# A change to a kernel

A Trainium2 kernel in Tile. Each change is traced through the code before it is run; then its result is given, and at the end why.

## The inputs

From the reference program:

~~~python
D_MODEL = 1024
BATCH = 1
SEQ = 256
DEPTH = 2
GRID_W = 64
CTX_LEN = 256
EPS = 1e-6
N_BRANCH = 3
M_HEADS = 4
M_DH = 128
M_WIDTH = M_HEADS * M_DH
M_CHUNK = 128
M_CONV = 3
M_FGATE_BIAS_LO = 3.0
M_FGATE_BIAS_HI = 6.0
A_HEADS = 8
A_NOPE = 64
A_ROPE = 32
A_VDIM = 64
A_QRANK = 384
A_KVRANK = 256
A_WIDTH = A_HEADS * A_VDIM
ATT_SCALE = (A_NOPE + A_ROPE) ** -0.5
Q_BLOCK = 128
ROPE_THETA = 10000.0
G_GROUPS = 4
G_CHUNK = 128
G_WIDTH = 512
G_DG = G_WIDTH // G_GROUPS
N_GROUPS = 4
EXP_PER_GROUP = 4
N_EXPERTS = N_GROUPS * EXP_PER_GROUP
TOP_K = 2
D_EXPERT = 512
IN_SPLIT = (M_WIDTH, M_WIDTH, M_WIDTH, M_WIDTH, 4 * M_HEADS, A_QRANK, A_KVRANK, A_ROPE,
            G_WIDTH, G_WIDTH, D_MODEL, D_MODEL, D_MODEL)
D_IN = sum(IN_SPLIT)
kernel_name = 'hybrid_mlstm_mla_gmlp_hmoe_diffusion_block'
~~~

The reference program's inputs, by name, type and shape:

~~~text
x: float32 [1, 256, 1024]
c: float32 [1, 1024]
ctx: float32 [1, 256, 1024]
c_ctx: float32 [1024]
w_ada: float32 [2, 1024, 6144]
b_ada: float32 [2, 6144]
norm1: float32 [2, 1024]
norm2: float32 [2, 1024]
final_norm: float32 [1024]
w_in: float32 [2, 1024, 6832]
m_conv: float32 [2, 3, 1024]
m_gate_b: float32 [2, 16]
m_norm: float32 [2, 512]
a_qnorm: float32 [2, 384]
a_wuq: float32 [2, 384, 768]
a_kvnorm: float32 [2, 256]
a_wukv: float32 [2, 256, 1024]
g_ws: float32 [2, 4, 128, 128]
g_bs: float32 [2, 4, 128]
g_vnorm: float32 [2, 512]
w_pa: float32 [2, 512, 1024]
w_pb: float32 [2, 512, 1024]
w_pc: float32 [2, 512, 1024]
w_out: float32 [2, 1024, 1024]
r_group: float32 [2, 1024, 4]
r_group_b: float32 [2, 4]
r_expert: float32 [2, 1024, 16]
r_expert_b: float32 [2, 16]
e_w1: float32 [2, 16, 1024, 512]
e_w3: float32 [2, 16, 1024, 512]
e_w2: float32 [2, 16, 512, 1024]
~~~

## The kernel

This version passes the check below. Parts that the changes do not touch are left out, as marked.

~~~python
from contextlib import ExitStack
import numpy as np
import concourse.bass as bass
import concourse.tile as tile
from concourse import mybir
from concourse.bass import ds
from concourse.masks import make_identity
from concourse._compat import with_exitstack
F32 = mybir.dt.float32
F32R = mybir.dt.float32r
BF16 = mybir.dt.bfloat16
I32 = mybir.dt.int32
AF = mybir.ActivationFunctionType
ALU = mybir.AluOpType
AX = mybir.AxisListType
PSUM = bass.MemoryType.PSUM
DRAM = bass.MemoryType.DRAM
P = 128
D = 1024
KT = 8
TC = 256
T = 512
EPS = 1e-6
NE = 16
DE = 512
NH = 4
AH = 8
ASC = 96 ** -0.5
BIG = float(2 ** 20)
SEGS = ((0, 0, TC), (1, TC, T))
C_BADA, C_N1, C_N2, C_CONV, C_QN, C_KVN, C_MN, C_GVN, C_MGB, C_FN, NVEC = 0, 48, 56, 64, 88, 91, 93, 97, 101, 102, 110
O_MQ, O_MK, O_MV, O_MO, O_MG, O_AQ, O_AKV, O_AKR, O_GU, O_GV, O_BRA, O_BRB, O_BRC = (
    0, 512, 1024, 1536, 2048, 2064, 2448, 2704, 2736, 3248, 3760, 4784, 5808)
PRE0 = 20
POOL0 = 0
POST0 = 24
PRE1 = 16
FIRST0 = ["b2"]*4+["a"]*2+["h"]*8+["w"]*2+["wa"]*2+["e2"]*2+["t2"]*4
RING0 = ["h"]*8+["w"]*2+["wa"]*2
FIRST1 = []
RING1 = ["h", "a", "h", "h", "w", "wa"]
YSPLIT = 32
START0 = 18
WHO = "1212101210121222"
TAGS = dict(a=9, w=2, wa=2, wh=2, wl=2, h=8, t2=4, e1=2, e2=2, cz=2, b2=6, ad=1)
SMALL = dict(r8=2, rt=2, gkr=1, mx=4, ars=2, ge=2, dn=2, oh=9, A=2, eq=2, eqm=2, tb=2)
class Ctx:
    def t(self, shape, dt, tag, name=None):
        return self.sb.tile(shape, dt, name=name or tag, tag=tag, bufs=TAGS[tag])
    def s(self, shape, dt, tag, name=None):
        return self.sp.tile(shape, dt, name=name or tag, tag=tag, bufs=SMALL.get(tag, 1))
    def mm(self):
        return self.pm.tile([P, 512], F32, name="mm", tag="mm")
    def bank(self, shape, name):
        return self.ps.tile(shape, F32, name=name, tag="sm")
def mm3(nc, ps, lh, ll, rh, rl, first, last):
    nc.tensor.matmul(ps, lh, rh, start=first, stop=False)
    nc.tensor.matmul(ps, lh, rl, start=False, stop=False)
    nc.tensor.matmul(ps, ll, rh, start=False, stop=last)
ROWS = dict(a=4, b2=1, cz=1, t2=1, e2=1)
def unit_rows(tag):
    return ROWS.get(tag, 2)
def split_from(g, hi, lo, src, eng=None):
    g.nc.scalar.activation(hi, src, AF.Copy)
    (eng or g.nc.vector).tensor_tensor(lo, src, hi.bitcast(F32), op=ALU.subtract)
class Pipe:
    def __init__(self, g, tags, look, hl_tags):
        self.g, self.tags, self.look, self.hl_tags = g, tags, look, hl_tags
        self.units, self.items, self.raws, self.ready = [], [], [], []
        self.pos = self.hl_i = self.pool = 0
    def add(self, key, parts, kt, nk, kind=""):
        tag = self.tags(len(self.units))
        nk = min(unit_rows(tag), nk)
        u = len(self.units)
        self.units.append((tag, [p[kt * P:(kt + nk) * P] for p in parts], nk))
        step = 2 if kind != "raw" else nk
        for o in range(0, nk, step):
            self.items.append((key, kt + o, min(step, nk - o), u, o, kind))
        return nk
    def add_matrix(self, key, parts, K, kind=""):
        kt = 0
        while kt < K:
            kt += self.add(key, parts, kt, K - kt, kind)
    def load(self, n):
        g = self.g
        while len(self.raws) < min(n, len(self.units)):
            tag, parts, nk = self.units[len(self.raws)]
            raw = g.t([P, unit_rows(tag), 512], F32, tag, "wraw")
            off = 0
            for src in parts:
                w = src.shape[-1]
                g.nc.sync.dma_start(raw[:, 0:nk, off:off + w], src.rearrange("(k p) f -> p k f", p=P))
                off += w
            self.raws.append((raw, off))
    def fill(self, n):
        g = self.g
        while len(self.ready) < min(n, len(self.items)):
            _, _, nk, u, o, kind = self.items[len(self.ready)]
            self.load(u + 1)
            raw, w = self.raws[u]
            if kind == "raw":
                self.ready.append(raw)
                continue
            if self.hl_tags[self.hl_i % len(self.hl_tags)] == "a":
                t = g.t([P, 2, 2, 512], F32R, "a", "whl")
                hi, lo = t[:, 0], t[:, 1]
            else:
                hi, lo = g.t([P, 2, 512], F32R, "wh", "whi"), g.t([P, 2, 512], F32R, "wl", "wlo")
            self.hl_i += 1
            if kind == "kv":
                for kk in range(nk):
                    split_from(g, hi[:, kk, :].rearrange("p (s h c) -> p h s c", s=2, c=64),
                               lo[:, kk, :].rearrange("p (s h c) -> p h s c", s=2, c=64),
                               raw[:, o + kk, :].rearrange("p (h s c) -> p h s c", s=2, c=64))
            else:
                eng = g.nc.gpsimd if self.pool and self.hl_i % self.pool == 0 else None
                split_from(g, hi[:, 0:nk, 0:w], lo[:, 0:nk, 0:w], raw[:, o:o + nk, 0:w], eng)
            self.ready.append((hi, lo))
    def peek(self):
        return self.items[self.pos][0]
    def next(self, key):
        self.fill(self.pos + 1 + self.look)
        k, kt, nk = self.items[self.pos][0:3]
        assert k == key, (k, key)
        r = self.ready[self.pos]
        self.ready[self.pos] = None
        self.pos += 1
        return kt, nk, r
    def matrix(self, key, K):
        kt = 0
        while kt < K:
            k0, nk, r = self.next(key)
            assert k0 == kt
            yield kt, nk, r
            kt += nk
            if self.g.ticking:
                tick(self.g)
            early(self.g)
def sweep(nk, n, last):
    return [(kk, c) for c in range(n) for kk in range(nk)] if last else [(kk, c) for kk in range(nk) for c in range(n)]
def fm_group(g, key, K, nch, rhs, ncols, evac):
    ps = [g.mm() for _ in range(nch)]
    for kt, nk, (hi, lo) in g.pipe.matrix(key, K):
        for kk, c in sweep(nk, nch, kt + nk == K):
            k = kt + kk
            rh, rl = rhs(k, c)
            cs = slice(c * P, (c + 1) * P)
            mm3(g.nc, ps[c][:, 0:ncols[c]], hi[:, kk, cs], lo[:, kk, cs], rh, rl, k == 0, k == K - 1)
    for c in range(nch):
        evac(c, ps[c][:, 0:ncols[c]])
def tm_group(g, key, K, tiles, lhs, evac):
    ps = [g.mm() for _ in tiles]
    for kt, nk, (hi, lo) in g.pipe.matrix(key, K):
        for kk, i in sweep(nk, len(tiles), kt + nk == K):
            k = kt + kk
            lh, ll = lhs(k, tiles[i])
            mm3(g.nc, ps[i], lh, ll, hi[:, kk, :], lo[:, kk, :], k == 0, k == K - 1)
    for i, t in enumerate(tiles):
        evac(t, ps[i])
def ada_load(g, l, gi, tag):
    n = 1 if tag == "a" else 2
    res = []
    for kp in range(n):
        raw = g.t([P, KT // n, 256], F32, tag, "adw")
        kr = D // n
        g.nc.sync.dma_start(raw, g.w_ada[l][kp * kr:(kp + 1) * kr, gi * 256:(gi + 1) * 256].rearrange("(k p) f -> p k f", p=P))
        res += [raw[:, kk, :] for kk in range(KT // n)]
    return res
class Ada:
    def __init__(self, g, l, pieces):
        self.g, self.l, self.pieces, self.n = g, l, pieces, 0
    def step(self, raws=None):
        g = self.g
        nc, l, n = g.nc, self.l, len(self.pieces)
        j = self.n
        if raws is None:
            raws = ada_load(g, l, self.pieces[j], "wa")
        if j == 0:
            self.ps = g.bank([P, 256], "adps")
        for k in range(KT):
            r = 32 * (k % 4)
            nc.tensor.matmul(self.ps[r:r + 32, :], g.sc62[:, k, 30 - 2 * j:62 - 2 * j], raws[k],
                             start=(j == 0 and k < 4), stop=(j == n - 1 and k >= 4))
        self.n += 1
        if self.n < n:
            return
        ev = g.t([P, 256], F32, "ad")
        nc.scalar.activation(ev, self.ps, AF.Copy)
        po = g.bank([P, 2, 32], "adpo")
# ... lines 190 to 202 left out
def tick(g, n=1):
    for _ in range(n):
        if g.pending:
            b = g.pending[0]
            b.step()
            if b.n == len(b.pieces):
                g.pending.pop(0)
def early(g):
    if g.first:
        g.first.pop(0)()
def norm_rstd(g, xcols, width, dim):
# ... lines 214 to 218 left out
    for i in range(n):
        sq = g.t([P, 512], F32, "t2", "sq")
        if i % 2 == 0:
            nc.scalar.activation(sq[:, 0:width], xcols[i], AF.Square)
# ... lines 223 to 225 left out
        nc.tensor.matmul(ss[r:r + 32, 0:width], g.ones[:, 0:32], sq[:, 0:width], start=(i < 4), stop=(i + 4 >= n))
    sp = g.t([P, 512], F32, "t2", "sp")
    nc.vector.tensor_copy(sp[0:32 * ng, 0:width], ss[0:32 * ng, 0:width])
    pt = g.bank([P, 4], "sst")
# ... lines 230 to 238 left out
def modulation(g, l, which, A):
    nc = g.nc
    sh, sc, nv = (0, 8, C_N1) if which == 1 else (24, 32, C_N2)
    def scale(k, n):
        nc.vector.scalar_tensor_tensor(A[:, k:k + n, :], g.ada[l][:, sc + k:sc + k + n, :], 1.0,
                                       g.vec[l][:, nv + k:nv + k + n, None].to_broadcast([P, n, 2]), op0=ALU.add, op1=ALU.mult)
    return A, lambda k, s: g.ada[l][:, sh + k, s:s + 1], scale
def norm_mixer(g, l):
    nc = g.nc
    rr, _ = norm_rstd(g, [g.xT[:, k, :] for k in range(KT)], T, D)
    A, B, scale = modulation(g, l, 1, g.s([P, KT, 2], F32, "A"))
    def chunk(k):
        if k % 2 == 0:
            scale(k, 2)
        u = g.t([P, 512], F32, "t2", "u")
        for s, a, b in SEGS:
            nc.vector.scalar_tensor_tensor(u[:, a:b], g.xT[:, k, a:b], A[:, k, s:s + 1], rr[:, a:b], op0=ALU.mult, op1=ALU.mult)
            nc.scalar.activation(g.h[k][:, 0, a:b], u[:, a:b], AF.Identity, bias=B(k, s))
            nc.vector.scalar_tensor_tensor(g.h[k][:, 1, a:b], u[:, a:b], B(k, s), g.h[k][:, 0, a:b].bitcast(F32),
                                           op0=ALU.add, op1=ALU.subtract)
    return chunk
def h_cols(g, k, a, b):
    return g.h[k][:, 0, a:b], g.h[k][:, 1, a:b]
R_LO, R_HI = slice(64, 96), slice(96, 128)
def rotate(g, dst, src):
    nc = g.nc
    t1 = g.s([P, 256], F32, "rt")
    nc.vector.tensor_tensor(t1[R_LO, :], src[R_LO, :], g.rope[R_LO, 0, :], op=ALU.mult)
    t2 = g.s([P, 256], F32, "rt")
    nc.vector.tensor_tensor(t2[R_LO, :], src[R_HI, :], g.rope[R_HI, 1, :], op=ALU.mult)
    nc.vector.tensor_tensor(dst, t1[R_LO, :], t2[R_LO, :], op=ALU.add)
def attention_proj(g, l):
    nc = g.nc
# ... lines 272 to 276 left out
    def ev1(c, ps):
        if c < 3:
            nc.scalar.activation(aqr[:, c, 0:wq], ps, AF.Copy)
        else:
            nc.vector.tensor_copy(g.gkr, ps)
# ... lines 282 to 286 left out
    def normed(raw, rr, n, width, col):
        hi = g.t([P, n, 512], F32R, "a", "nhi")
        lo = g.t([P, n, 512], F32R, "a", "nlo")
        for c in range(n):
            u = g.t([P, 512], F32, "t2", "u")
            nc.vector.scalar_tensor_tensor(u[:, 0:width], raw[:, c, 0:width], g.vec[l][:, col + c:col + c + 1],
                                           rr[:, 0:width], op0=ALU.mult, op1=ALU.mult)
            split_from(g, hi[:, c, 0:width], lo[:, c, 0:width], u[:, 0:width])
        return hi, lo
    rr, _ = norm_rstd(g, [aqr[:, c, 0:wq] for c in range(3)], wq, 384)
    qh, ql = normed(aqr, rr, 3, wq, C_QN)
    rr, _ = norm_rstd(g, [akr[:, c, :] for c in range(2)], T, 256)
# ... lines 299 to 309 left out
        def evq(c, ps, gi=gi):
            dst = qT(gi * 4 + c)
            lc = TC - q0
            if lc:
                nc.scalar.activation(dst[0:96, 0:lc], ps[0:96, 0:lc], AF.Copy)
            nc.scalar.activation(dst[0:64, lc:wq], ps[0:64, lc:wq], AF.Copy)
            rotate(g, dst[R_LO, lc:wq], ps[:, lc:wq])
# ... lines 317 to 323 left out
        _, _, (hi, lo) = g.pipe.next(("ukv", gi))
# ... lines 325 to 341 left out
def attention(g, l, qT, kT, va):
# ... lines 343 to 346 left out
    for qt in range(q0, 4):
# ... lines 348 to 351 left out
        for h in range(AH):
# ... lines 353 to 362 left out
            for j in range(nk):
                nc.tensor.transpose(pt[:, j, :], pr[:, j * P:(j + 1) * P], g.ident)
            pts = g.t([P, 4, P], F32, "e2", "pts")
            if h % 2:
                nc.vector.tensor_copy(pts[:, 0:nk, :], pt[:, 0:nk, :])
# ... lines 368 to 382 left out
def mlstm_gates(g, l):
# ... lines 384 to 395 left out
    nc.scalar.activation(e, gS[:, :, :, 4:8], AF.Abs)
    e2 = g.s([P, 4, 2, 4], F32, "ge", "ge2")
    nc.scalar.activation(e2, e, AF.Exp, scale=-1.0)
    e3 = g.s([P, 4, 2, 4], F32, "ge", "ge3")
    nc.scalar.activation(e3, e2, AF.Ln, bias=1.0)
    lf = g.s([P, 4, 2, 4], F32, "lf")
    nc.vector.scalar_tensor_tensor(lf.rearrange("p a b c -> p (a b) c"),
# ... lines 403 to 424 left out
    be = g.s([8, 4], F32, "be")
# ... lines 426 to 447 left out
    M = g.s([P, 4, 2, 4], F32, "M")
# ... lines 449 to 468 left out
    def evac(c, ps):
        col = C_CONV + which * 4 + c
        wt = lambda tap: g.vec[l][:, col + 8 * tap:col + 8 * tap + 1]
        z = y[:, c, lo_t:T]
        nc.scalar.activation(z, ps, AF.Copy, scale=wt(1))
        for s, x0, x1 in segs:
            x0, x1 = x0 - lo_t, x1 - lo_t
            nc.vector.scalar_tensor_tensor(z[:, x0 + 1:x1], ps[:, x0:x1 - 1], wt(0), z[:, x0 + 1:x1], op0=ALU.mult, op1=ALU.add)
            nc.vector.scalar_tensor_tensor(z[:, x0:x1 - 1], ps[:, x0 + 1:x1], wt(2), z[:, x0:x1 - 1], op0=ALU.mult, op1=ALU.add)
# ... lines 478 to 502 left out
def mlstm(g, l, gates, qc, kc, ktok, v1):
# ... lines 504 to 507 left out
    ST = {}
# ... lines 509 to 511 left out
    for j in range(4):
        for d in range(2):
# ... lines 514 to 516 left out
            if j < 3:
                kw = g.t([P, NH, 129], F32, "b2", "kw")
                nc.vector.tensor_tensor(kw, v1[:, t], ee[:, 2, j, d, :, None].to_broadcast([P, NH, 129]), op=ALU.mult)
                Cn = g.t([P, NH, 129], F32, "b2", "C")
                for hp in range(2):
                    pc = g.bank([P, 2, 129], "pc")
# ... lines 523 to 531 left out
            if need_out:
# ... lines 533 to 543 left out
                W = g.t([P, NH, P], F32, "e1", "W")
                for h in range(NH):
                    last = nc.scalar.activation(W[:, h, :], pw[:, h, :], AF.Exp, bias=a_[:, j, d, h:h + 1])
                PT = g.t([P, NH, P], F32, "e1", "PT")
                nc.vector.tensor_tensor(PT, ST[t], W, op=ALU.mult)
                nd = g.t([P, NH, 129], F32, "b2", "nd")
                for hp in range(2):
                    hsl = slice(hp * 2, hp * 2 + 2)
# ... lines 552 to 570 left out
                else:
                    hb = g.t([P, NH, P], F32, "e2", "hb")
                    nc.vector.tensor_tensor(hb, nd[:, :, 0:128], dn[:, :, None].to_broadcast([P, NH, P]), op=ALU.mult)
                    nc.vector.tensor_tensor(hs[:, t], hs[:, t], hb, op=ALU.add)
# ... lines 575 to 577 left out
def out_tiles(l):
    return range(4) if l == 0 else range(2, 4)
def gate_proj(g, l):
    nc = g.nc
    w = g.w_in[l]
    tiles = out_tiles(l)
    lo_t = tiles[0] * P
    res = []
    for off in (O_MO, O_GV):
        dst = g.t([P, 4, 512], F32, "a", "gp")
        tm_group(g, ("gp", off), KT, tiles, lambda k, t: h_cols(g, k, t * P, (t + 1) * P),
                 lambda t, ps, dst=dst: nc.scalar.activation(dst[:, t, :], ps, AF.Copy))
        res.append(dst)
    gu = g.t([P, 4, 512], F32, "a", "gu")
    fm_group(g, "gu", KT, 4, lambda k, c: h_cols(g, k, lo_t, T), [T - lo_t] * 4,
             lambda c, ps: nc.scalar.activation(gu[:, c, lo_t:T], ps, AF.Copy))
    return res[0], res[1], gu
def group_rstd(g, src, tiles, tag):
    nc = g.nc
    ms = g.s([P, 4, 4], F32, tag)
    for t in tiles:
        sq = g.t([P, 4, P], F32, "t2", "sqg")
        v = src(t)
        nc.vector.tensor_tensor(sq, v, v, op=ALU.mult)
        nc.vector.tensor_reduce(ms[:, t, :], sq, axis=AX.X, op=ALU.add)
    sl = ms[:, tiles[0]:tiles[-1] + 1, :]
    nc.scalar.activation(sl, sl, AF.Sqrt, scale=1.0 / P, bias=g.eps)
    nc.vector.reciprocal(sl, sl)
    return ms
def gmlp(g, l, gv, gu, after):
    nc = g.nc
    tiles = out_tiles(l)
    lo_t = tiles[0] * P
    gws = g.t([P, 4, P], F32, "t2", "gws")
    nc.gpsimd.dma_start(gws, g.gws_d[l])
    gbs = g.t([P, 4, P], F32, "t2", "gbs")
    nc.gpsimd.dma_start(gbs, g.gbs_d[l:l + 1].to_broadcast([P, 4, P]))
    with g.tc.issue_after(after.ins):
# ... lines 616 to 620 left out
    for t in tiles:
# ... lines 622 to 624 left out
        for c in range(4):
            nc.tensor.matmul(ps[:, c, :], v[:, c, :], gws[:, c, :], start=True, stop=True)
        y = g.t([P, 4, P], F32, "t2", "yg")
        ts_ = slice(t * P, (t + 1) * P)
        for c in range(4):
# ... lines 630 to 632 left out
def mlstm_out(g, l, hs, smo, after):
    nc = g.nc
    tiles = out_tiles(l)
# ... lines 636 to 639 left out
    for t in tiles:
        y = g.t([P, NH, P], F32, "t2", "ym")
        nc.vector.tensor_tensor(y, hs[:, t], ms[:, t, :, None].to_broadcast([P, NH, P]), op=ALU.mult)
        nc.vector.tensor_tensor(y, y, smo[:, t, :].rearrange("p (h c) -> p h c", c=P), op=ALU.mult)
# ... lines 644 to 649 left out
def branch(g, l, off, yx, y, mode, yHL=None):
# ... lines 651 to 657 left out
    for half in range(2):
        sg = [None] * 4
        def ev(c, ps):
            sg[c] = g.t([P, 512], F32, "b2", "sg")
            nc.scalar.activation(sg[c][:, 0:wd], ps, AF.Sigmoid)
        o = off + half * 512
        fm_group(g, ("br", o), KT, 4, lambda k, c: h_cols(g, k, lo_t, T), [wd] * 4, ev)
        def ev2(c, ps, half=half):
            dst = y[half][:, c, 0:wd]
            if mode == 0:
                nc.vector.tensor_tensor(dst, ps, sg[c][:, 0:wd], op=ALU.mult)
            else:
                t = g.t([P, 512], F32, "cz", "bt")
                nc.vector.tensor_tensor(t[:, 0:wd], ps, sg[c][:, 0:wd], op=ALU.mult)
                if mode == 1:
                    nc.vector.tensor_tensor(dst, dst, t[:, 0:wd], op=ALU.add)
                else:
                    nc.vector.tensor_tensor(t[:, 0:wd], dst, t[:, 0:wd], op=ALU.add)
                    split_from(g, yHL[half][0][:, c, 0:wd], yHL[half][1][:, c, 0:wd], t[:, 0:wd])
# ... lines 677 to 692 left out
def mixer(g, l):
    nc = g.nc
    seq = mixer_seq(g, l)
    if l == 0:
        g.pipe = Pipe(g, lambda i: ("w", "wa")[i % 2] if i < START0 else "w", 1, ["w"])
        for m in seq:
            g.pipe.add_matrix(*m)
        raws = {}
        for i in range(4):
            for gi in (i, 4 + i):
                raws[gi] = ada_load(g, 0, gi, "a")
            g.pipe.load(i + 1)
    else:
        g.pipe = Pipe(g, lambda i: ("w", "wa")[i % 2], 1, ["w"])
        for m in seq:
            g.pipe.add_matrix(*m)
        g.pipe.load(1)
    g.h = [g.t([P, 2, T], F32R, "h") for _ in range(KT)]
    chunk = norm_mixer(g, l)
    if l == 0:
        def pair(i):
            b = Ada(g, 0, (i, 4 + i))
            for gi in b.pieces:
                b.step(raws[gi])
            chunk(2 * i)
            chunk(2 * i + 1)
# ... lines 719 to 748 left out
        def ev(c, ps, half=half):
            j = half * 4 + c
            for s, x0, x1 in segs:
                nc.vector.scalar_tensor_tensor(g.xT[:, j, x0:x1], ps[:, x0 - lo_t:x1 - lo_t], g.ada[l][:, 16 + j, s:s + 1],
                                               g.xT[:, j, x0:x1], op0=ALU.mult, op1=ALU.add)
# ... lines 754 to 757 left out
def first_argmax(g, o, v, vmax, shape, tag):
    nc = g.nc
    n = len(shape) - 2
    e = g.s([P, 4] + shape[2:], F32, tag)[:, 0:shape[1]]
    w4 = g.w4[:, None, :] if n == 1 else g.w4[:, None, None, :]
    nc.vector.tensor_tensor(e, v, vmax.to_broadcast(shape), op=ALU.is_equal)
    nc.vector.tensor_tensor(e, e, w4.to_broadcast(shape), op=ALU.mult)
    m = g.s([P, 4] + shape[2:-1] + [1], F32, tag + "m")[:, 0:shape[1]]
    nc.vector.tensor_reduce(m, e, axis=AX.X, op=ALU.max)
    nc.vector.tensor_tensor(o, e, m.to_broadcast(shape), op=ALU.is_equal)
def router_prep(g, l):
    nc = g.nc
    segs = SEGS if l == 0 else SEGS[1:]
    rw = g.t([P, KT, 32], F32, "b2", "rw")
    nc.gpsimd.dma_start(rw, g.rw_d[l])
    A, B, scale = modulation(g, l, 2, g.cp.tile([P, KT, 2], F32, name="A2", tag="A2"))
    scale(0, KT)
    rwa = g.t([P, 2, KT, 32], F32, "b2", "rwa")
    for s, _, _ in segs:
        nc.vector.tensor_tensor(rwa[:, s], rw, A[:, :, s:s + 1].to_broadcast([P, KT, 32]), op=ALU.mult)
# ... lines 778 to 781 left out
    evB = g.cp.tile([P, 2], F32, name="evB", tag="evB")
# ... lines 783 to 786 left out
    cb = g.cp.tile([P, 2, 32], F32, name="cb", tag="cb")
    nc.vector.tensor_tensor(cb, pcB, g.rb[l][:, None, :].to_broadcast([P, 2, 32]), op=ALU.add)
    return A, B, rwa, cb
def route(g, l):
# ... lines 791 to 804 left out
    for s, a, b in segs:
        for k in range(KT):
            q = 32 * (k % 4)
            nc.tensor.matmul(pl[q:q + 32, a - x0:b - x0], rwa[:, s, k, :], g.xT[:, k, a:b], start=(k < 4), stop=(k >= 4))
    le = g.t([P, 512], F32, "t2", "le")
    nc.scalar.activation(le[:, 0:Tm], pl[:, 0:Tm], AF.Copy)
    plt = g.mm()[:, 0:128].rearrange("p (a b) -> p a b", b=32)
# ... lines 812 to 818 left out
    for k in range(0, KT, 2):
        us = []
        for c in range(2):
            u = g.t([P, 512], F32, "t2", "u")
            us.append(u)
            nc.vector.tensor_tensor(u[:, 0:Tm], g.xT[:, k + c, x0:T], rr[:, 0:Tm], op=ALU.mult)
            for s, a, b in segs:
                o = slice(a - x0, b - x0)
                m = int(WHO[2 * (k + c) + s])
                if m == 1:
                    nc.gpsimd.tensor_scalar(u[:, o], u[:, o], A[:, k + c, s:s + 1], B(k + c, s), op0=ALU.mult, op1=ALU.add)
                elif m == 2:
                    nc.vector.tensor_scalar(u[:, o], u[:, o], A[:, k + c, s:s + 1], B(k + c, s), op0=ALU.mult, op1=ALU.add)
                else:
                    nc.scalar.activation(u[:, o], u[:, o], AF.Identity, scale=A[:, k + c, s:s + 1], bias=B(k + c, s))
        f = slice(k * P, (k + 2) * P)
        for j in range(nt // 2):
            pt = g.bank([P, 2, 2, P], "pt")
            for i in range(2):
                for c in range(2):
                    t = 2 * j + i
                    nc.tensor.transpose(pt[:, i, c, :], us[c][:, t * P:(t + 1) * P], g.ident)
            h = r.tok[:, :, f] if l else g.t([P, 2, 256], F32, "b2", "htok")
            nc.scalar.activation(h, pt.rearrange("p i c f -> p i (c f)"), AF.Copy)
            if l == 0:
                nc.sync.dma_start(g.h2d[j * 256:(j + 1) * 256, f].rearrange("(i p) f -> p i f", p=P), h)
    gl = lg[:, 0:nt, 0:4]
    el = lg[:, 0:nt, 4:20].rearrange("p t (a b) -> p t a b", b=4)
    s4 = [P, nt, 4]
    s44 = [P, nt, 4, 4]
    sm = lambda name, shape: g.s(shape, F32, name)
    sm4 = lambda name, *d: g.s([P, 4] + list(d), F32, name)[:, 0:nt]
    v1 = sm4("v1m", 4, 1)
    nc.vector.tensor_reduce(v1, el, axis=AX.X, op=ALU.max)
    gm = sm4("gm", 1)
    nc.vector.tensor_reduce(gm, gl, axis=AX.X, op=ALU.max)
    o = [sm4(f"o{k}", 4, 4) for k in range(2)]
    first_argmax(g, o[0], el, v1, s44, "eq")
    sel = sm4("sel", 4)
    first_argmax(g, sel, gl, gm, s4, "gq")
    e2 = sm4("e2r", 4, 4)
    nc.vector.scalar_tensor_tensor(e2, o[0], -3.0e38, el, op0=ALU.mult, op1=ALU.add)
    v2 = sm4("v2m", 4, 1)
    nc.vector.tensor_reduce(v2, e2, axis=AX.X, op=ALU.max)
    first_argmax(g, o[1], e2, v2, s44, "eq")
    r.Ek = Ek = sm("Ek", [P, 2, 4, 4, 4])
    for k in range(2):
        nc.vector.tensor_tensor(Ek[:, k, 0:nt], o[k], sel[:, :, :, None].to_broadcast(s44), op=ALU.mult)
    E = sm("E", [P, 4, 16])
    Ev = E.rearrange("p t (a b) -> p t a b", b=4)
    Eb = g.s([P, 4, 16], BF16, "Eb")
    nc.vector.tensor_tensor(Eb.rearrange("p t (a b) -> p t a b", b=4)[:, 0:nt], Ek[:, 0, 0:nt], Ek[:, 1, 0:nt], op=ALU.add)
    nc.vector.tensor_tensor(Ev[:, 0:nt], Ek[:, 0, 0:nt], Ek[:, 1, 0:nt], op=ALU.add)
    pr = g.mm()[:, 0:80].rearrange("p (a b) -> p a b", b=16)
    for i in range(nt + 1):
        for i2 in range(i):
            nc.tensor.matmul(pr[:, i, :], g.onesb, Eb[:, i2, :], start=(i2 == 0), stop=(i == nt and i2 == i - 1))
        if i < nt:
            nc.tensor.matmul(pr[:, i, :], g.slt, Eb[:, i, :], start=(i == 0), stop=True)
    r.rp = rp = sm("rp", [P, 4, 16])
    nc.vector.scalar_tensor_tensor(rp[:, 0:nt], pr[:, 0:nt], 1.0, E[:, 0:nt], op0=ALU.add, op1=ALU.mult)
    def weights():
        r.rk = rk = sm("rk", [P, 5, 16])
        nc.vector.tensor_copy(rk[:, 0:nt + 1], pr[:, 0:nt + 1])
        mc = sm("mc", [P, 1])
        nc.vector.tensor_reduce(mc, rk[:, nt, :], axis=AX.X, op=ALU.max)
        r.mci = g.s([P, 1], I32, "mci")
        nc.vector.tensor_copy(r.mci, mc)
        gd = sm4("gd", 5)
        nc.vector.tensor_tensor(gd[:, :, 0:4], gl, gm.to_broadcast(s4), op=ALU.subtract)
        d = sm4("d21", 4)
        nc.vector.tensor_tensor(d, v2.rearrange("p t a b -> p t (a b)"), v1.rearrange("p t a b -> p t (a b)"), op=ALU.subtract)
        nc.vector.tensor_tensor(d, d, sel, op=ALU.mult)
        nc.vector.tensor_reduce(gd[:, :, 4:5], d, axis=AX.X, op=ALU.add)
        ge = sm4("gexp", 5)
        nc.scalar.activation(ge, gd, AF.Exp)
        gs = sm4("gs", 1)
        nc.vector.tensor_reduce(gs, ge[:, :, 0:4], axis=AX.X, op=ALU.add)
        s2 = sm4("s2", 1)
        nc.vector.tensor_scalar(s2, ge[:, :, 4:5], 1.0, None, op0=ALU.add)
        nc.vector.tensor_tensor(s2, s2, gs, op=ALU.mult)
        r.pw = pw = sm4("pw", 2)
        nc.vector.reciprocal(pw[:, :, 0:1], s2)
        nc.vector.tensor_tensor(pw[:, :, 1:2], pw[:, :, 0:1], ge[:, :, 4:5], op=ALU.mult)
        r.wE = sm4("wE", 16)
        w2 = sm4("wE2", 16)
        for k, dst in ((0, r.wE), (1, w2)):
            nc.vector.tensor_tensor(dst, Ek[:, k, 0:nt].rearrange("p t a b -> p t (a b)"), pw[:, :, k:k + 1].to_broadcast([P, nt, 16]), op=ALU.mult)
        nc.vector.tensor_tensor(r.wE, r.wE, w2, op=ALU.add)
    r.weights = weights
    return r
def overflow_tokens(g, r, i):
    nc = g.nc
    x = []
    for q in range(2):
        if r.tok is None:
            row = g.s([P, 512], F32, "ow")
            nc.sync.dma_start(row, g.h2d[i * P:(i + 1) * P, q * 512:(q + 1) * 512])
        else:
            row = r.tok[:, i, q * 512:(q + 1) * 512]
        pt = g.bank([P, 4, P], "pt")
        for c in range(4):
            nc.tensor.transpose(pt[:, c, :], row[:, c * P:(c + 1) * P], g.ident)
        x.append(g.t([P, 4, P], F32, "b2", "ox"))
        nc.scalar.activation(x[q], pt, AF.Copy)
    return x
def overflow_expert(g, l, x, e, put):
    nc = g.nc
    def product(ps, lhs, wsrc, K, cols):
        for k in range(K):
            raw = g.s([P, 512], F32, "ow")
            nc.sync.dma_start(raw, wsrc[l, ds(e, 1), k * P:(k + 1) * P, cols].rearrange("o p f -> p (o f)"))
            nc.tensor.matmul(ps, lhs(k), raw, start=(k == 0), stop=(k == K - 1))
    ph = []
    for wsrc in (g.e_w1, g.e_w3):
        ph.append(g.mm())
        product(ph[-1], lambda k: x[k // 4][:, k % 4, :], wsrc, KT, slice(0, DE))
    s = g.t([P, 512], F32, "cz", "os")
    nc.scalar.activation(s, ph[0], AF.Silu)
    nc.vector.tensor_tensor(s, s, ph[1], op=ALU.mult)
    pt = g.bank([P, 4, P], "pt")
    for c in range(4):
        nc.tensor.transpose(pt[:, c, :], s[:, c * P:(c + 1) * P], g.ident)
    gt = g.t([P, 4, P], F32, "cz", "ogt")
    nc.scalar.activation(gt, pt, AF.Copy)
    for q in range(2):
        py = g.mm()
        product(py, lambda k: gt[:, k, :], g.e_w2, 4, slice(q * 512, (q + 1) * 512))
        put(q, py)
def overflow(g, l, r, cap, put_tile):
    nc = g.nc
    nt = r.nt
    wt = g.s([P, 4, 16], F32, "ovw")
    nc.vector.tensor_scalar(wt[:, 0:nt], r.rk[:, 0:nt], float(cap) - 0.5, None, op0=ALU.is_gt)
    nc.vector.tensor_tensor(wt[:, 0:nt], wt[:, 0:nt], r.wE, op=ALU.mult)
    for i in range(nt):
        x = overflow_tokens(g, r, i)
        acc = [g.t([P, 512], F32, "b2", "acc") for _ in range(2)]
        for a in acc:
            nc.vector.memset(a, 0.0)
        with g.tc.For_i(0, NE) as e:
            def put(q, py):
                nc.vector.scalar_tensor_tensor(acc[q], py, wt[:, i, ds(e, 1)], acc[q], op0=ALU.mult, op1=ALU.add)
            overflow_expert(g, l, x, e, put)
        put_tile(i, acc)
def w2_view(g, l, e, q):
    return g.e_w2[l, e][:, q * 512:(q + 1) * 512]
def moe_rows(g, r, st, cap=P):
    nc = g.nc
    nt = r.nt
    n_tok = nt * P
    idx = g.s([P, 16, 1], I32, "idx")
    sw = g.s([P, 16], F32, "sw")
    wp = g.s([P, 4, 16, 3], BF16, "wp")
    def slots(e):
        ohs = []
        pt = g.mm()[:, 0:2]
        for i in range(nt):
            oh = g.s([P, P], BF16, "oh")
            ohs.append(oh)
            nc.vector.tensor_scalar(oh, g.iota, r.rp[:, i, e:e + 1], None, op0=ALU.is_equal)
            nc.tensor.matmul(pt, oh, g.pln[:, i, :], start=(i == 0), stop=(i == nt - 1))
        tb = g.s([P, 2], F32, "tb")
        nc.vector.tensor_copy(tb, pt)
        nc.vector.scalar_tensor_tensor(idx[:, e, :], tb[:, 0:1], BIG + 256.0, tb[:, 1:2], op0=ALU.add, op1=ALU.add)
        return ohs
    def slot_weights(e, ohs):
        pt = g.mm()[:, 0:3]
        for i in range(nt):
            nc.tensor.matmul(pt, ohs[i], wp[:, i, e, :], start=(i == 0), stop=(i == nt - 1))
        nc.vector.tensor_reduce(sw[:, e:e + 1], pt, axis=AX.X, op=ALU.add)
    def weight_planes():
        rest = g.s([P, 4, 16], F32, "rest")
        nc.vector.tensor_copy(wp[:, :, :, 0], r.wE)
        nc.vector.tensor_tensor(rest, r.wE, wp[:, :, :, 0], op=ALU.subtract)
        nc.vector.tensor_copy(wp[:, :, :, 1], rest)
        nc.vector.tensor_tensor(wp[:, :, :, 2], rest, wp[:, :, :, 1], op=ALU.subtract)
    xg = r.xg
    def gather(e):
        nc.gpsimd.indirect_dma_start(out=xg[(e // 2) % 2][:, e % 2, :], out_offset=None, in_=g.h2d,
                                     in_offset=bass.IndirectOffsetOnAxis(ap=idx[:, e, 0:1], axis=0),
                                     bounds_check=n_tok - 1, oob_is_err=False)
    def prep(e):
        x = g.t([P, 2, KT, P], F32R, "a", "x")
        for q in range(2):
            pt = g.bank([P, 4, P], "pt")
            for c in range(4):
                k = q * 4 + c
                nc.tensor.transpose(pt[:, c, :], xg[(e // 2) % 2][:, e % 2, k * P:(k + 1) * P], g.ident)
            split_from(g, x[:, 0, q * 4:q * 4 + 4, :], x[:, 1, q * 4:q * 4 + 4, :], pt)
        return x
    def second(e, G):
        pt = g.bank([P, 4, P], "pt")
        for c in range(4):
            nc.tensor.transpose(pt[:, c, :], G[:, c * P:(c + 1) * P], g.ident)
        split = [y_split(e, q) for q in range(2)]
        if not all(split):
            gt = g.t([P, 4, P], F32, "e2", "gt")
            nc.scalar.activation(gt, pt, AF.Copy)
        if any(split):
            gh, gl = [g.t([P, 4, P], F32R, "cz", "gtr") for _ in range(2)]
            split_from(g, gh, gl, pt)
        ysb = g.t([P, D], F32, "a", "ysb")
        for q in range(2):
            py = g.bank([P, 512], "py")
            for kt, nk, raw in st.matrix(("y", e, q), 4):
                for kk in range(nk):
                    k = kt + kk
                    if split[q]:
                        mm3(nc, py, gh[:, k, :], gl[:, k, :], raw[0][:, kk, :], raw[1][:, kk, :], k == 0, k == 3)
                    else:
                        nc.tensor.matmul(py, gt[:, k, :], raw[:, kk, :], start=(k == 0), stop=(k == 3))
            nc.scalar.activation(ysb[:, q * 512:(q + 1) * 512], py, AF.Copy, scale=sw[:, e:e + 1])
        nc.gpsimd.indirect_dma_start(out=g.fsum, out_offset=bass.IndirectOffsetOnAxis(ap=idx[:, e, 0:1], axis=0),
                                     in_=ysb, in_offset=None, bounds_check=n_tok - 1, oob_is_err=False, compute_op=ALU.add)
    ohs = {}
    for e in range(2):
        ohs[e] = slots(e)
        gather(e)
    xs = {0: prep(0)}
    r.weights()
    weight_planes()
    for e in range(4):
        if e >= 2:
            ohs[e] = slots(e)
        if e == 2:
            gather(e)
        slot_weights(e, ohs.pop(e))
    pend = None
    for e in range(NE):
# ... lines 1049 to 1056 left out
        at = [0, 0]
        while min(at) < KT:
            w = st.peek()[2]
            k0, nk, (hi, lo) = st.next(("h", e, w))
            for kk in range(nk):
                k = k0 + kk
                mm3(nc, ph[w], x[:, 0, k, :], x[:, 1, k, :], hi[:, kk, :], lo[:, kk, :], k == 0, k == KT - 1)
            at[w] += nk
        G = g.t([P, 512], F32, "e1", "G")
        nc.scalar.activation(G, ph[0], AF.Silu)
        nc.vector.tensor_tensor(G, G, ph[1], op=ALU.mult)
        if e == 1:
            cnt = nc.values_load(r.mci[0:1, 0:1], min_val=0, max_val=T)
            with g.tc.If(cnt > cap):
                def put(i, acc):
                    for q in range(2):
                        nc.sync.dma_start(g.fsum[i * P:(i + 1) * P, q * 512:(q + 1) * 512], acc[q])
                overflow(g, 0, r, cap, put)
        if pend is not None:
# ... lines 1076 to 1091 left out
def moe_chip(g, r, st, cap=64):
# ... lines 1093 to 1099 left out
    with g.tc.If(cnt > cap):
        def put(i, acc):
            for q in range(2):
                pt = g.bank([P, 4, P], "pt")
                for c in range(4):
                    nc.tensor.transpose(pt[:, c, :], acc[q][:, c * P:(c + 1) * P], g.ident)
                sl = facc[:, q * 4:q * 4 + 4, i * P:(i + 1) * P]
                nc.vector.tensor_tensor(sl, sl, pt, op=ALU.add)
        overflow(g, 1, r, cap, put)
    def prep(gi):
        oh = g.t([P, 2, 2, P], F32, "e1", "oh2")
        for i in range(nt):
            for s in range(2):
                e = 2 * gi + s
                cs = slice(s * cap, (s + 1) * cap)
                nc.vector.tensor_scalar(oh[:, 0, i, cs], g.iota[:, 0:cap], r.rp[:, i, e:e + 1], None, op0=ALU.is_equal)
                nc.vector.tensor_scalar(oh[:, 1, i, cs], g.iota[:, 0:cap], r.rp[:, i, e:e + 1], wE[:, i, e:e + 1], op0=ALU.is_equal, op1=ALU.mult)
        x = g.t([P, KT, P], F32, "wh", "x1")
        for q in range(2):
            pt = g.bank([P, 4, P], "pt")
            for c in range(4):
                k = q * 4 + c
                for i in range(nt):
                    nc.tensor.matmul(pt[:, c, :], tok[:, i, k * P:(k + 1) * P], oh[:, 0, i, :], start=(i == 0), stop=(i == nt - 1))
            if q == 0:
                nc.scalar.activation(x[:, 0:4, :], pt, AF.Copy)
            else:
                nc.vector.tensor_copy(x[:, 4:8, :], pt)
        pc = g.bank([P, 2, P], "pcw")
        for i in range(nt):
            nc.tensor.transpose(pc[:, i, :], oh[:, 1, i, :], g.ident)
        cw = g.t([P, 2, P], F32, "e2", "cw")
        nc.vector.tensor_copy(cw, pc)
        return x, cw
    def second(gi, G, cw):
        pt = g.bank([P, 4, P], "pt")
        for c in range(4):
            nc.tensor.transpose(pt[:, c, :], G[:, c * P:(c + 1) * P], g.ident)
        gt = g.t([P, 4, P], F32, "b2", "gt")
        nc.scalar.activation(gt, pt, AF.Copy)
        ysb = g.t([P, D], F32, "wl", "ysb")
        for q in range(2):
            py = g.bank([P, 512], "py")
            for kt, nk, raws in paired(st, ("y", gi, q), 4):
                for kk in range(nk):
                    k = kt + kk
                    for s in range(2):
                        hs = slice(s * cap, (s + 1) * cap)
                        nc.tensor.matmul(py[hs, :], gt[:, k, hs], raws[s][:, kk, :], start=(k == 0), stop=(k == 3))
            nc.scalar.activation(ysb[:, q * 512:(q + 1) * 512], py, AF.Copy)
        for q in range(4):
            pf = g.bank([P, 2, 256], "pf")
            for c in range(2):
                k = q * 2 + c
                nc.tensor.matmul(pf[:, c, :], ysb[:, k * P:(k + 1) * P], cw.rearrange("p a b -> p (a b)"), start=True, stop=True)
            nc.vector.tensor_tensor(facc[:, q * 2:q * 2 + 2, :], facc[:, q * 2:q * 2 + 2, :], pf, op=ALU.add)
    xs = {0: prep(0)}
    pend = None
    n = NE // 2
    for gi in range(n):
        if gi + 1 < n:
            xs[gi + 1] = prep(gi + 1)
        x, cw = xs.pop(gi)
        ph = [g.mm() for _ in range(2)]
        for w in range(2):
            for kt, nk, raws in paired(st, ("h", gi, w), KT):
                for kk in range(nk):
                    k = kt + kk
                    for s in range(2):
                        hs = slice(s * cap, (s + 1) * cap)
                        nc.tensor.matmul(ph[w][hs, :], x[:, k, hs], raws[s][:, kk, :], start=(k == 0), stop=(k == KT - 1))
        G = g.t([P, 512], F32, "cz", "G")
        nc.scalar.activation(G, ph[0], AF.Silu)
        nc.vector.tensor_tensor(G, G, ph[1], op=ALU.mult)
        if pend is not None:
            second(*pend)
        pend = (gi, G, cw)
    second(*pend)
    return facc
def paired(st, key, K):
    kt = 0
    while kt < K:
        a = st.next(key + (0,))
        b = st.next(key + (1,))
        assert a[0:2] == b[0:2] and a[0] == kt
        yield kt, a[1], (a[2], b[2])
        kt += a[1]
def y_split(e, q):
    i = 2 * e + q
    return (i + 1) * YSPLIT // 32 > i * YSPLIT // 32
def stream_rows(g):
    n0 = len(FIRST0)
    st = Pipe(g, lambda i: FIRST0[i] if i < n0 else RING0[(i - n0) % len(RING0)], 3, ["w", "a"])
    st.pool = POOL0
    def ys(e):
        for q in range(2):
            st.add_matrix(("y", e, q), [w2_view(g, 0, e, q)], 4, "" if y_split(e, q) else "raw")
    for e in range(NE):
        at = [0, 0]
        while min(at) < KT:
            w = 0 if at[0] <= at[1] else 1
            at[w] += st.add(("h", e, w), [(g.e_w1, g.e_w3)[w][0, e]], at[w], KT - at[w])
        if e:
            ys(e - 1)
    ys(NE - 1)
    return st
def stream_pairs(g):
    n0 = len(FIRST1)
    st = Pipe(g, lambda i: FIRST1[i // 2] if i < 2 * n0 else RING1[(i // 2 - n0) % len(RING1)], 0, [])
    def add(key, srcs, K):
        kt = 0
        while kt < K:
            for s in range(2):
                nk = st.add(key + (s,), [srcs[s]], kt, K - kt, "raw")
            kt += nk
    def ys(gi):
        for q in range(2):
            add(("y", gi, q), [w2_view(g, 1, 2 * gi + s, q) for s in range(2)], 4)
    for gi in range(NE // 2):
        for w, src in enumerate((g.e_w1, g.e_w3)):
            add(("h", gi, w), [src[1, 2 * gi + s] for s in range(2)], KT)
        if gi:
            ys(gi - 1)
    ys(NE // 2 - 1)
    return st
@with_exitstack
def block_kernel(ctx, tc, x_t, c_t, vecs, w_ada, w_in, w_gk, w_uq2, a_wukv, gws, gbs, w_pa, w_pb, w_pc, w_out,
                 rw, rb, e_w1, e_w3, e_w2, rope, lsel, mask, pln, out):
    nc = tc.nc
    g = Ctx()
    g.nc, g.tc = nc, tc
    g.w_ada, g.w_in, g.w_gk, g.w_uq2, g.a_wukv = w_ada, w_in, w_gk, w_uq2, a_wukv
    g.x_t = x_t
    g.w_pa, g.w_pb, g.w_pc, g.w_out = w_pa, w_pb, w_pc, w_out
    g.e_w1, g.e_w3, g.e_w2 = e_w1, e_w3, e_w2
    g.gws_d, g.gbs_d, g.rw_d = gws, gbs, rw
    g.cp = cp = ctx.enter_context(tc.tile_pool(name="cp", bufs=1))
    g.sb = ctx.enter_context(tc.tile_pool(name="sb", bufs=1))
    g.pm = ctx.enter_context(tc.tile_pool(name="pm", bufs=4, space=PSUM))
    g.ps = ctx.enter_context(tc.tile_pool(name="ps", bufs=4, space=PSUM))
    dp = ctx.enter_context(tc.tile_pool(name="dp", bufs=1, space=DRAM))
    g.ticking = False
    g.first = []
    def const(name, shape, src=None, dt=F32, eng=None):
        t = cp.tile(shape, dt, name=name, tag=name)
        if src is not None:
            (eng or nc.scalar).dma_start(t, src)
        return t
    cs = const("cs", [P, KT, 2], c_t, eng=nc.sync)
    g.sc62 = const("sc62", [P, KT, 62])
    nc.vector.memset(g.sc62, 0.0)
    g.xT = const("xT", [P, KT, T])
    for k in range(0, KT, 4):
        nc.sync.dma_start(g.xT[:, k:k + 4, :], x_t[:, k:k + 4, :])
    nc.scalar.activation(g.sc62[:, :, 30:32], cs, AF.Silu)
    g.vec = [const(f"vec{l}", [P, NVEC], vecs[l]) for l in range(2)]
    g.lsel = const("lsel", [P, 32], lsel)
    g.ident = const("ident", [P, P])
    make_identity(nc, g.ident)
    g.ones = const("ones", [P, P])
    nc.gpsimd.memset(g.ones, 1.0)
    g.eps = const("eps", [P, 1])
    nc.gpsimd.memset(g.eps, EPS)
    g.triF = const("triF", [P, P])
    nc.gpsimd.affine_select(g.triF, g.ones, [[1, P]], ALU.is_ge, 0.0, base=0, channel_multiplier=-1)
    g.triB = const("triB", [P, P])
    nc.gpsimd.affine_select(g.triB, g.ones, [[-1, P]], ALU.is_ge, 0.0, base=0, channel_multiplier=1)
    g.anti = const("anti", [P, P])
    nc.gpsimd.affine_select(g.anti, g.ones, [[1, P]], ALU.is_equal, 0.0, base=-(P - 1), channel_multiplier=1)
    g.identb = const("identb", [P, P], dt=BF16)
    nc.vector.tensor_copy(g.identb, g.ident)
    g.onesb = const("onesb", [P, P], dt=BF16)
    nc.vector.tensor_copy(g.onesb, g.ones)
    slt = g.t([P, 512], F32, "t2", "sltf")[:, 0:P]
    nc.vector.tensor_tensor(slt, g.triF, g.ident, op=ALU.subtract)
    g.slt = const("slt", [P, P], dt=BF16)
    nc.vector.tensor_copy(g.slt, slt)
    io = g.t([P, 512], F32, "t2", "iotaf")[:, 0:P]
    nc.gpsimd.iota(io, [[1, P]], base=1, channel_multiplier=0, allow_small_or_imprecise_dtypes=True)
    g.iota = const("iota", [P, P], dt=BF16)
    nc.vector.tensor_copy(g.iota, io)
    g.w4 = const("w4", [P, 4])
    nc.gpsimd.iota(g.w4, [[-1, 4]], base=4, channel_multiplier=0, allow_small_or_imprecise_dtypes=True)
    g.rope = const("rope", [P, 2, 256])
    nc.gpsimd.dma_start(g.rope[64:128], rope)
    mk = g.t([P, 2, P], F32, "t2", "maskr")
    nc.gpsimd.dma_start(mk, mask)
    g.mask = []
    for d in range(2):
        m = const(f"mask{d}", [P, P], dt=BF16)
        nc.vector.tensor_copy(m, mk[:, d, :])
        g.mask.append(m)
    plf = const("plf", [P, 4, 2], pln, eng=nc.gpsimd)
    g.pln = const("pln", [P, 4, 2], dt=BF16)
# ... lines 1294 to 1296 left out
    g.h2d = dp.tile([512, D], F32, name="h2d", tag="h2d")
    g.fsum = dp.tile([512, D], F32, name="fsum", tag="fsum")
    g.pending = [Ada(g, l, range(a, a + 8)) for l, a in ((0, 8), (0, 16), (1, 0), (1, 8), (1, 16))]
    with tc.tile_pool(name="mx0", bufs=1) as g.sp:
        mixer(g, 0)
    st = stream_rows(g)
    st.load(PRE0)
    with tc.tile_pool(name="moe0", bufs=1) as g.sp:
        r = route(g, 0)
        st.load(POST0)
        moe_rows(g, r, st)
    with tc.tile_pool(name="mx1", bufs=1) as g.sp:
        mixer(g, 1)
    st = stream_pairs(g)
    st.load(PRE1)
    with tc.tile_pool(name="moe1", bufs=1) as g.sp:
        r = route(g, 1)
        r.weights()
        facc = moe_chip(g, r, st)
        for k in range(KT):
            x = g.xT[:, k, TC:T]
            nc.vector.scalar_tensor_tensor(x, facc[:, k, :], g.ada[1][:, 40 + k, 1:2], x, op0=ALU.mult, op1=ALU.add)
        rr, _ = norm_rstd(g, [g.xT[:, k, TC:T] for k in range(KT)], TC, D)
# ... lines 1320 to 1324 left out
def host_layout(inputs):
    f = lambda n: np.asarray(inputs[n])
    A = {}
# ... lines 1328 to 1373 left out
    cc = np.tile(np.arange(64, dtype=np.float32), rows)
# ... lines 1375 to 1395 left out
_OUT = (P, KT, 256)
def from_chip(o):
    return np.ascontiguousarray(np.asarray(o).transpose(2, 1, 0)).reshape(1, 256, D)
def kernel(**inputs):
# ... lines 1400 to 1403 left out
    for name, a in host_layout(inputs).items():
        arrays[f"in_{name}"] = a
        args.append(nc.dram_tensor(f"in_{name}", a.shape, mybir.dt.from_np(a.dtype), kind="ExternalInput").ap())
    args.append(nc.dram_tensor("out_0", _OUT, F32, kind="ExternalOutput").ap())
# ... lines 1408 to 1412 left out
~~~

## The check

Each version is built for the chip and then run in the instruction-level simulator with its race detector on. The run must end, and the outputs must be finite and agree with the reference within bounds. A version can fail by a data race, a semaphore race, a deadlock, NaN or inf, wrong values, a read of memory that it has not written, or a refusal by the build. The simulator fills memory that was never written with NaN and refuses most reads of bytes that still belong to an earlier tile. Tile gives a tile its slot at its first write; tiles of one tag take their slots in the order in which the code first writes them, while other ready work may be reordered; a deadlock over slots is found when the kernel is built.

## Change 1, to the kernel above

~~~diff
--- before.py
+++ after.py
@@ -31,12 +31,13 @@
 C_BADA, C_N1, C_N2, C_CONV, C_QN, C_KVN, C_MN, C_GVN, C_MGB, C_FN, NVEC = 0, 48, 56, 64, 88, 91, 93, 97, 101, 102, 110
 O_MQ, O_MK, O_MV, O_MO, O_MG, O_AQ, O_AKV, O_AKR, O_GU, O_GV, O_BRA, O_BRB, O_BRC = (
     0, 512, 1024, 1536, 2048, 2064, 2448, 2704, 2736, 3248, 3760, 4784, 5808)
-PRE0 = 20
+PRE0 = 18
 POOL0 = 0
-POST0 = 24
+AHEAD0 = 13
+POST0 = 18
 PRE1 = 16
-FIRST0 = ["b2"]*4+["a"]*2+["h"]*8+["w"]*2+["wa"]*2+["e2"]*2+["t2"]*4
-RING0 = ["h"]*8+["w"]*2+["wa"]*2
+FIRST0 = []
+RING0 = ["b2"]*4+["a"]*2+["h"]*8+["w"]*2+["wa"]*2
 FIRST1 = []
 RING1 = ["h", "a", "h", "h", "w", "wa"]
 YSPLIT = 32
@@ -67,7 +68,7 @@
     def __init__(self, g, tags, look, hl_tags):
         self.g, self.tags, self.look, self.hl_tags = g, tags, look, hl_tags
         self.units, self.items, self.raws, self.ready = [], [], [], []
-        self.pos = self.hl_i = self.pool = 0
+        self.pos = self.hl_i = self.pool = self.ahead = 0
     def add(self, key, parts, kt, nk, kind=""):
         tag = self.tags(len(self.units))
         nk = min(unit_rows(tag), nk)
@@ -96,7 +97,7 @@
         g = self.g
         while len(self.ready) < min(n, len(self.items)):
             _, _, nk, u, o, kind = self.items[len(self.ready)]
-            self.load(u + 1)
+            self.load(u + 1 + self.ahead)
             raw, w = self.raws[u]
             if kind == "raw":
                 self.ready.append(raw)
@@ -919,7 +920,7 @@
         pt = g.bank([P, 4, P], "pt")
         for c in range(4):
             nc.tensor.transpose(pt[:, c, :], row[:, c * P:(c + 1) * P], g.ident)
-        x.append(g.t([P, 4, P], F32, "b2", "ox"))
+        x.append(g.t([P, 4, P], F32, "e2", "ox"))
         nc.scalar.activation(x[q], pt, AF.Copy)
     return x
 def overflow_expert(g, l, x, e, put):
@@ -953,9 +954,9 @@
     nc.vector.tensor_tensor(wt[:, 0:nt], wt[:, 0:nt], r.wE, op=ALU.mult)
     for i in range(nt):
         x = overflow_tokens(g, r, i)
-        acc = [g.t([P, 512], F32, "b2", "acc") for _ in range(2)]
-        for a in acc:
-            nc.vector.memset(a, 0.0)
+        t = g.t([P, 2, 512], F32, "a", "acc")
+        nc.vector.memset(t, 0.0)
+        acc = [t[:, q, :] for q in range(2)]
         with g.tc.For_i(0, NE) as e:
             def put(q, py):
                 nc.vector.scalar_tensor_tensor(acc[q], py, wt[:, i, ds(e, 1)], acc[q], op0=ALU.mult, op1=ALU.add)
@@ -1190,7 +1191,7 @@
 def stream_rows(g):
     n0 = len(FIRST0)
     st = Pipe(g, lambda i: FIRST0[i] if i < n0 else RING0[(i - n0) % len(RING0)], 3, ["w", "a"])
-    st.pool = POOL0
+    st.pool, st.ahead = POOL0, AHEAD0
     def ys(e):
         for q in range(2):
             st.add_matrix(("y", e, q), [w2_view(g, 0, e, q)], 4, "" if y_split(e, q) else "raw")
~~~

### Trace

1. The diff, hunk by hunk.
- Constants: `PRE0` 20 to 18, `POST0` 24 to 18, new `AHEAD0 = 13`, `FIRST0 = []`, and `RING0` becomes b2×4, a×2, h×8, w×2, wa×2 (18 entries). `FIRST0` and `RING0` set the tags of the layer-0 weight units.
- `Pipe.__init__`: new field `ahead = 0`.
- `Pipe.fill`: `self.load(u + 1 + self.ahead)`, so raw DMAs are traced 13 units ahead of the split.
- `overflow_tokens`: `ox` moves from tag b2 (6 slots) to e2 (2 slots).
- `overflow`: two b2 `acc` tiles become one `[P, 2, 512]` F32 tile of tag a (9 slots), with one memset.
- `stream_rows`: `st.ahead = AHEAD0`. The other pipes keep 0.

2. Unit list. Rows per tag: b2 1, a 4, h, w and wa 2. `nk = min(unit_rows(tag), nk)`.
- Expert 0: u0 w1 k0, u1 w3 k0, u2 w1 k1, u3 w3 k1 (b2); u4 w1 k2-5, u5 w3 k2-5 (a); u6 w1 k6-7, u7 w3 k6-7 (h).
- Expert 1: u8..u13 (h), u14, u15 (w) cover eight 2-row pieces.
- `ys(0)`: u16, u17 (wa) for q=0; q=1 takes u18..u21 (b2, one row each).
- Expert 2: u22, u23 (a, k0-3), u24..u27 (h). `ys(1)`: u28..u31 (h).
`y_split` with `YSPLIT = 32` gives i+1 > i, always true, so every item is split. `matrix` asserts `k0 == kt` and advances by `nk`; one-row y items satisfy that, and `second` loops `range(nk)`. Keys and indices stay consistent for any tag sequence.

3. Slots during `route(g, 0)`. `st.load(18)` holds b2 4 of 6, a 2, h 8 of 8, w 2 of 2, wa 2 of 2. `rw`, `rwa` and `htok` have two b2 slots left. These are the same first 18 units as before, and the old e2 units u18, u19 are gone. `u` and `le` use t2, which no unit holds now. `st.load(POST0)` adds nothing. Counting it: `rw` is released after its last reads in `router_prep`, `rwa` after the `pl` matmuls, then `htok` rotates through two slots and each is freed by its store to `g.h2d`. No cycle arises here.

4. Can a look-ahead load wait for a slot whose release is traced later? Item to unit: items 0-3 = u0-u3, items 4,5 = u4, items 6,7 = u5, item n = u(n-2) from item 8 up to item 23 = u21. A split of unit u loads up to index u+13. A unit j reuses its tag's slot: b2 u18, u19 need free slots (6 − 4 = 2, free once `htok` ends); u20 needs u0 gone; h u24 needs u6; w u32 needs u14; wa u34 needs u16. The ring distance is 18, so load j depends on the split of u(j−18) at the latest, and j ≤ u+13 gives j−18 ≤ u−5. That split was traced earlier. For b2, with six slots, the distance is looser: u36 is the ninth b2 unit and needs the third, u2. Middle trip: splitting u23 loads u36, long after u18 was split. Last trip: `min(n, len(self.units))` caps the load. Outside the `If`, every raw slot is released by instructions traced before the DMA that wants it.

5. State at `with g.tc.If(cnt > cap)` (e == 1). Expert 0 is items 0-9, expert 1 items 10-17. The last `next` has `pos = 17` and calls `fill(17 + 1 + 3)`, so items 0-20 are split; item 20 = u18. Its load is `18 + 1 + 13 = 32`, so u0..u31 are loaded. Lines 1049 to 1056 are left out; for e ≤ 1 no `second` has run, since `pend` is consumed after the `If`. Unconsumed raws: u19, u20, u21 (b2, 3 slots), u22, u23 (a), u24..u31 (h, 8). All of these DMAs can land before the block: u24..u31 need u6..u13, split in items 8-15. Raw w u32 is not yet traced.

6. Tag a inside the block, 9 slots. `hl_tags = ["w", "a"]` puts odd items on a. Items 18, 19, 20 are split and unread: item 19 holds one a slot, items 18 and 20 hold both wh and both wl slots. Item 20's wh slot is freed by item 16's matmuls, before the block. Live a tiles: u22, u23, item 19, two `xg` buffers if they are tag a (allocated in lines left out), and at most the `x` of expert 2 from `prep`. That is six. `acc` needs one more; `put` stores it to `g.fsum` inside the block, so the four trips of `i` rotate through the three spare slots. Its 4 KiB per partition is under the 8 KiB of `[P, 4, 512]` F32, so the tag does not grow.

7. Tag e2 inside the block, 2 slots. `ox` takes both, written by `nc.scalar.activation(x[q], pt, AF.Copy)` and read by the matmuls in `For_i`. Is any e2 tile live across the block? The e2 raw units are removed from the stream, and `gt` in `second` is skipped because `all(split)` holds. Trip i+1 writes `ox` after trip i's loop ends, which frees both. `[P, 4, P]` F32 is 2 KiB, the shape of `pts`. The overflow no longer touches b2, so the three b2 raws do not block it.

8. The same `overflow` in layer 1. `moe_chip` enters its `If` before `prep(0)`, so no `cw` (e2) is live. `st.load(16)` with `RING1[(i // 2) % 6]` gives pairs h, a, h, h, w, wa, h, a: four a slots. `r.tok` and `facc` come from lines left out; with tag a they would bring the count near seven, leaving room for `acc`. The printed lines show no exhaustion.

9. Operands. `nc.vector.memset(t, 0.0)` writes all of `t` before `scalar_tensor_tensor` reads `acc[q]`; both views are SBUF F32 slices, with `py` the only PSUM input. `acc[q][:, c * P:(c + 1) * P]` feeds the transpose and `acc[q]` the store, both contiguous rows. The `put` that follows it on VectorE is ordered through the tile. Splits read only `raw[:, o:o + nk, 0:w]`, the rows the DMA wrote.

10. The sync queue. A raw load stalled on a slot sits ahead of later raw loads of its tag. Its release is a ScalarE/VectorE split of a unit loaded earlier, whose wh/wl or a slot is freed by matmuls of earlier items. `gather` and the scatter go through gpsimd. In steady state tag a holds two raws (the next pair is loaded 18 units later, after the first is split), about two `whl`, two `x`, `ysb` and possibly two `xg`: nine at the trace peak, and `ysb` or `whl` waits only on earlier consumers.

11. Weighing. No index, value or uninitialised read changes; only slot pressure does. The riskiest points are tag a near its nine slots and the `acc` tile inside the `If`, closed by the count of six in step 6, and by `AHEAD0 = 13` staying below the ring length of 18. A build-time slot deadlock through the lines left out remains possible but is not shown. The version is expected to pass.

Verdict before the run: it passes the check (chance of passing: 77 in 100).

### Result

The version deadlocked.

~~~text
DeadlockException: Deadlock detected!
Tile oh_6779 (needed by I-6780, InstTensorScalarPtr from kernel.py::980) is waiting for a slot of tag 'oh' (without tag= or offset=, a tile's tag is its name) of pool 'moe0' (bufs=9); all of that tag's slots are held by oh_6367, oh_6370, oh_6373, oh_6376, oh_6565, oh_6568, oh_6571, oh_6574, oh_6776.
Tile whi_6300 (needed by I-6302, InstActivation from kernel.py::65) is waiting for a slot of tag 'wh' of pool 'sb' (bufs=2); all of that tag's slots are held by whi_5734, whi_5757.
Tile acc_5806 (needed by I-5784, BassTileConditionalBlock from kernel.py::1071) is waiting for a slot of tag 'a' of pool 'sb' (bufs=9); only 6 of that tag's slots are held (by whl_5746, wraw_5607, wraw_5618, x_5636, xg_5113, xg_5114), but this control-flow block can't start until as many are free as its body uses.
Tile wraw_6422 (needed by I-6423, InstDMACopy from kernel.py::93) is waiting for a slot of tag 'b2' of pool 'sb' (bufs=6); all of that tag's slots are held by wraw_5572, wraw_5584, wraw_5595, wraw_6335, wraw_6399, wraw_6411.
Tile wraw_6457 (needed by I-6458, InstDMACopy from kernel.py::93) is waiting for a slot of tag 'h' of pool 'sb' (bufs=8); all of that tag's slots are held by wraw_5675, wraw_5686, wraw_5698, wraw_5709, wraw_5721, wraw_5732, wraw_5744, wraw_5755.
Tile wraw_6611 (needed by I-6612, InstDMACopy from kernel.py::93) is waiting for a slot of tag 'w' of pool 'sb' (bufs=2); all of that tag's slots are held by wraw_6287, wraw_6298.
Tile wraw_6634 (needed by I-6635, InstDMACopy from kernel.py::93) is waiting for a slot of tag 'wa' of pool 'sb' (bufs=2); all of that tag's slots are held by wraw_6312, wraw_6320.
If the tiles on a line above must be live at the same time, raise bufs= for their tag or give some of them another tag.
  line 1409, in kernel: with tile.TileContext(nc) as tc:
~~~

## Trying a fix

The line for `acc_5806` is the fault. Tag a has 9 slots and 6 are held, so 3 are free, but the conditional block I-5784 may start only when as many are free as its body uses. In layer 0 `nt` is 4, and `overflow` calls `g.t([P, 2, 512], F32, "a", "acc")` in each unrolled trip, so the body uses four. Step 6 counted the six holders but let four tiles rotate through three. The held `whl_5746`, `wraw_5607`, `wraw_5618` and `x_5636` are needed by work after the block; likely the `xg` pair is too. The other lines queue behind it. Moving `acc` to tag a set this off. One `acc` allocated before the loop cuts the demand to one slot and keeps the look-ahead and the tag. It also mends layer 1's two trips.

~~~diff
--- before.py
+++ after.py
@@ -953,7 +953,7 @@
     nc.vector.tensor_scalar(wt[:, 0:nt], r.rk[:, 0:nt], float(cap) - 0.5, None, op0=ALU.is_gt)
     nc.vector.tensor_tensor(wt[:, 0:nt], wt[:, 0:nt], r.wE, op=ALU.mult)
+    t = g.t([P, 2, 512], F32, "a", "acc")
     for i in range(nt):
         x = overflow_tokens(g, r, i)
-        t = g.t([P, 2, 512], F32, "a", "acc")
         nc.vector.memset(t, 0.0)
         acc = [t[:, q, :] for q in range(2)]
~~~

The block now asks tag a for one slot while three are free. Each trip's `memset` waits for the previous trip's reads of `t`, so values stay right, and no space is added. `ox` still needs both e2 slots, which the printed code leaves free. The remaining risk is a later deadlock hidden by this one: tag a's traced peak is about nine of nine, with some allocations in left-out lines. Passing is likely. Chance of passing: 82 in 100.

The patched version passed the check.

The run confirms that tag a no longer blocks the `If` and that no second deadlock follows; the patched version was not run on a chip. The patch cures the fault for the check and keeps the ring, the look-ahead and the tag. It gives up separate accumulators: each trip's `memset` waits for the previous trip's reads. "`nt` is 4" rests on a left-out line. "It also mends layer 1's two trips": no message showed a fault there.

## Why change 1 failed

The rule comes from the message: a conditional block starts only when as many slots are free as its body uses. That tiles which follow one another in unrolled trips count separately is inferred: three free slots were not enough, although one `acc` tile at a time would do. The patched version fits a cap at the tag's slots: its body allocates eight `ox` tiles in two e2 slots. Before the change the body used no a tile, and b2 raws stood only in `FIRST0`, consumed before the block.

On a chip. The build stops while the instructions are being ordered, so no program exists and nothing reaches a chip.

The trace in hindsight. Step 6 closed wrongly: "`acc` needs one more; ... so the four trips of `i` rotate through the three spare slots." It assumed that a conditional block needs only its peak of live tiles. The printed code shows a static Python loop inside `with g.tc.If(cnt > cap)`, scheduled as one unit. Asking who frees the held slots leads to work written after the block.

Step 7 leaned on the same rotation for `ox`; its conclusion holds, since the patched version leaves those tiles alone and passes. Step 11 called the point "closed by the count of six", when that count shows the shortage. It also placed any slot deadlock in "the lines left out", while the allocation that causes it stands in the printed `overflow`.

To carry over. When a change adds a tile to a Tile `If` body, moves one there to another tag, or deepens a prefetch on that tag, count every tile of the tag that the unrolled body allocates, not only those live at once. Compare that count, likely capped at the tag's number of slots, with the slots left by tiles whose readers are written after the block.
